# A change to a kernel

A Trainium2 kernel in raw Bass. Each change is traced through the code before it is run; then its result is given, and at the end why.

## The inputs

From the reference program:

~~~python
D_MODEL = 1024
BATCH = 1
SEQ = 512
DEPTH = 2
DEC_BATCH = 8
DEC_SEQ = 16
PAST_LEN = 256
CHUNK = 64
Q_BLOCK = 128
N_A = DEPTH // 2
N_B = DEPTH - N_A
SB_HEADS = 16
SB_HEAD_DIM = D_MODEL // SB_HEADS
SB_WIDTH = SB_HEADS * SB_HEAD_DIM
DA_HEADS = 8
DA_HEAD_DIM = D_MODEL // (2 * DA_HEADS)
DA_V_DIM = 2 * DA_HEAD_DIM
DA_WIDTH = DA_HEADS * DA_V_DIM
DA_QK_WIDTH = DA_HEADS * 2 * DA_HEAD_DIM
ROT_DIM = DA_HEAD_DIM // 4
ROPE_THETA = 500000.0
NORM_EPS = 1e-6
MASK_VALUE = -1e30
kernel_name = "yoco_stickbreak_diffattn_stream_step"
_drawn_inputs = setup_inputs
def setup_inputs(seed: int = 0) -> dict:
    key = jax.random.key(seed)
    ks = jax.random.split(key, 32)
    f32 = jnp.float32
    D = D_MODEL
    sd = D ** -0.5
    def nrm(k, shape, s=1.0):
        return jax.random.normal(k, shape, f32) * s
    def gain(k, shape):
        return 1.0 + 0.05 * jax.random.normal(k, shape, f32)
    return {
        "x_prompt": nrm(ks[0], (BATCH, SEQ, D)),
        "x_sample": nrm(ks[1], (DEC_BATCH, DEC_SEQ, D)),
        "c_prompt": nrm(ks[2], (BATCH, D)),
        "c_sample": nrm(ks[3], (DEC_BATCH, D)),
        "cache_a_k": nrm(ks[4], (N_A, DEC_BATCH, PAST_LEN, SB_HEADS, SB_HEAD_DIM)),
        "cache_a_v": nrm(ks[5], (N_A, DEC_BATCH, PAST_LEN, SB_HEADS, SB_HEAD_DIM)),
        "cache_b_k": nrm(ks[6], (DEC_BATCH, PAST_LEN, DA_HEADS, 2, DA_HEAD_DIM)),
        "cache_b_v": nrm(ks[7], (DEC_BATCH, PAST_LEN, DA_HEADS, DA_V_DIM)),
        "ln_pre_a": gain(ks[8], (N_A, D)),
        "ln_post_a": gain(ks[9], (N_A, D)),
        "mod_w_a": nrm(ks[10], (N_A, D, 3 * D), sd),
        "mod_b_a": nrm(ks[11], (N_A, 3 * D), 0.02),
        "w_in_a": nrm(ks[12], (N_A, D, 4 * SB_WIDTH), sd),
        "w_out_a": nrm(ks[13], (N_A, SB_WIDTH, D), SB_WIDTH ** -0.5),
        "ln_kv": gain(ks[14], (D,)),
        "mod_w_kv": nrm(ks[15], (D, 2 * D), sd),
        "mod_b_kv": nrm(ks[16], (2 * D,), 0.02),
        "w_kv_b": nrm(ks[17], (D, DA_QK_WIDTH + DA_WIDTH), sd),
        "ln_pre_b": gain(ks[18], (N_B, D)),
        "ln_post_b": gain(ks[19], (N_B, D)),
        "mod_w_b": nrm(ks[20], (N_B, D, 3 * D), sd),
        "mod_b_b": nrm(ks[21], (N_B, 3 * D), 0.02),
        "w_in_b": nrm(ks[22], (N_B, D, DA_QK_WIDTH + DA_WIDTH), sd),
        "w_out_b": nrm(ks[23], (N_B, DA_WIDTH, D), DA_WIDTH ** -0.5),
        "lambda_q1": nrm(ks[24], (N_B, DA_HEAD_DIM), 0.1),
        "lambda_k1": nrm(ks[25], (N_B, DA_HEAD_DIM), 0.1),
        "lambda_q2": nrm(ks[26], (N_B, DA_HEAD_DIM), 0.1),
        "lambda_k2": nrm(ks[27], (N_B, DA_HEAD_DIM), 0.1),
        "subln_b": gain(ks[28], (N_B, DA_V_DIM)),
    }
def setup_inputs(seed=0):
    import zlib
    import numpy as np
    out = dict(_drawn_inputs(seed))
    spreads = {}
    factors = {'mod_b_kv': 2.701, 'lambda_q1': 5.746, 'lambda_k1': 8.0}
    for name, (base, spread) in spreads.items():
        noise = np.random.default_rng([zlib.crc32(name.encode()), seed]).standard_normal(out[name].shape)
        drawn = base * np.exp(spread * noise) if base else spread * noise
        out[name] = __import__('jax').numpy.asarray(drawn.astype(out[name].dtype))
    for name, factor in factors.items():
        out[name] = (out[name] * factor).astype(out[name].dtype)
    return out
~~~

## The kernel

This version passes the check below. Parts that the changes do not touch are left out, as marked.

~~~python
import math
from contextlib import ExitStack
import numpy as np
import concourse.bass as bass
from concourse import mybir
from concourse.alu_op_type import AluOpType as ALU
F32 = mybir.dt.float32
BF16 = mybir.dt.bfloat16
F32R = mybir.dt.float32r
ACT = mybir.ActivationFunctionType
AX = mybir.AxisListType
P = 128
D = 1024
KT = D // P
SEQ = 512
NT = SEQ // P
NSEQ = 8
NEW = 16
TT = NT + 1
TOK = TT * P
# ... lines 21 to 23 left out
PAIRS = 8
HD = 64
NC = 512
ROWS = 1 + NSEQ
# ... lines 28 to 33 left out
HEAD = 8
# ... lines 35 to 68 left out
def build(nc, i, o):
    ctx = ExitStack()
    with ctx:
        def sb(name, shape, dt=F32):
            return ctx.enter_context(nc.sbuf_tensor(name, shape, dt))
        def sem(name):
            return ctx.enter_context(nc.semaphore(name))
# ... lines 76 to 83 left out
        X, RA, RB, RC, RD, KN = (region(20) for _ in range(6))
        X_r, RA_r = (rounded[:, 20 * KB * n:20 * KB * (n + 1)] for n in range(2))
        WR, RH = region(16), region(5)
        def tok(r):
            return r.rearrange("p (t n) -> p t n", t=TT)
        def feat(r):
            return r.rearrange("p (k n) -> p k n", k=KT)
        def sub(r, a, n):
            return r[:, int(a * KB):int(a * KB) + n]
        def cut(r, a, /, **dims):
            names = " ".join(dims)
            return sub(r, a, math.prod(dims.values())).rearrange(f"p ({names}) -> p {names}", **dims)
        hhl = sb("h_parts", [P, 2, KT, TOK], F32R)
        whl = sb("w_parts", [P, 2, 2, 2 * NC], F32R)
        hhi, hlo = hhl[:, 0], hhl[:, 1]
# ... lines 99 to 125 left out
        cT, cin = cut(RH, 0, k=KT, r=32), cut(RH, 1, k=KT, r=ROWS)
        lamv = cut(RH, 1.5, a=4, d=HD)
        mraw = [cut(r, a, k=2, n=2 * NC) for r, a in ((WR, 8), (RC, 0), (X, 0))]
        gvec = [[sub(X, 8 * l + 4 * b, D) for b in range(2)] for l in range(2)]
        def msum(m):
            return sub(RH, 3, NC) if m % 2 == 0 else sub(RC, 16, NC) if m < NF else sub(X, 16, NC)
        xh, h32a = tok(KN), feat(RB)
        kT, qT, v, knat, qnat = feat(RA), feat(RB), tok(RC), tok(RD), tok(KN)
        gT = [feat(RD), feat(RC)]
        xh2, hkv32, hb32 = tok(RC), feat(RD), feat(RB)
        kbT, qbT, vb, kbn, qbn, obuf = feat(RA), feat(RB), tok(RD), tok(KN), tok(X), tok(X)
        ysb = tok(KN)
        junk = [sub(RH, 2 * b, NC) for b in range(2)]
        AT = cut(KN, 0, h=2, j=NT, q=NC)
        beta, stay, ex = cut(X, 0, b=4, n=NC), cut(X, 8, b=4, n=NC), cut(X, 16, b=2, n=NC)
        pr, wT = cut(KN, 0, b=2, c=2, n=NC), cut(KN, 8, b=2, n=NC)
        def halves(r, k):
            return r[:, k:k + 4, 0:SEQ].rearrange("p (k c) n -> p k c n", c=2)
        kc = [cut(WR, 8, k=PK, c=2, n=NC), halves(kT, 0)]
        vc = [halves(kT, 4), cut(KN, 0, k=PK, c=2, n=NC)]
# ... lines 146 to 154 stand in the diff
        ktcb = [cut(KN, 8.5 * b, k=PAIRS, n=KEYS) for b in range(2)]
        qbb = cut(KN, 17, k=PAIRS, n=32)
        WTW = P + NEW
        swT = cut(KN, 18, k=3, n=WTW)
        gate0 = G[0][:, :, :].rearrange("p a n -> p (a n)")
        spr, cmat, osb = cut(gate0, 0, g=2, n=KEYS), cut(gate0, 3, g=2, n=P), cut(gate0, 4, b=4, n=2 * P)
        osq = qbT[:, 4:6, 0:SEQ]
        ps = [ctx.enter_context(nc.psum_tensor(f"bank{b}", [P, NC], F32)) for b in range(8)]
# ... lines 163 to 193 left out
        SL = 4
        A0, YA, B0, YB = 0, 6, 8, 14
# ... lines 196 to 199 left out
        for ci, (kind, _, _) in enumerate(chunks):
# ... lines 201 to 227 left out
        for ci in range(YA):
# ... lines 229 to 243 left out
        s_const, s_mask, s_c, s_vec, s_lam_in = (sem(n) for n in ("const_in", "mask_in", "c_in", "vectors_in", "lambda_in"))
        s_x = [sem(f"x_in{t}") for t in range(TT)]
        s_spread = sem("spread_rounded")
        s_maskb, s_silu_c, s_cz, s_lam, s_lamx = (sem(n) for n in (
            "masks_cast", "silu_c", "c_zeroed", "lambda_dots", "lambda_exp"))
        s_gb, s_first = sem("gate_vectors_in"), [sem(f"first_in{n}") for n in range(NF)]
        s_w, s_mw = [sem(f"weights_in{b}") for b in range(2)], [sem(f"mod_weights_in{b}") for b in range(2)]
        s_whi, s_wlo, s_wu = sem("w_high"), sem("w_low"), sem("w_slot_used")
        s_mu, s_macc, s_msum, s_mout, s_mdone = (sem(n) for n in (
            "mod_slot_used", "mod_first_summed", "mod_partial_read", "mod_out", "mod_read"))
        s_dve = sem("dve_chain")
        s_ss, s_sqrt, s_rstd, s_xh0, s_xh = (sem(n) for n in (
            "squares_summed", "sqrt_done", "rstd_ready", "normed_first", "normed_dve"))
        NORM_DVE = [NT] + list(range(NT))
        s_tr, s_trA, s_trV = sem("transposed"), sem("transposed_read_act"), sem("transposed_read_dve")
        s_pj, s_pjA, s_pjV = sem("projected"), sem("projected_read_act"), sem("projected_read_dve")
        s_hhi, s_hlo, s_hhs, s_hls = sem("h_high"), sem("h_low"), sem("h_high_samples"), sem("h_low_samples")
        s_stored = {n: sem("stored_" + n) for n in ("ak", "av", "bk", "bv")}
        s_rot = sem("rotated")
        s_yv, s_ysr, s_yr, s_x2, s_xr, s_xs, s_skv = (sem(n) for n in (
# ... lines 264 to 269 stand in the diff
            "z_ready", "sigmoids", "scanned", "a_ready", "t_ready", "at_ready", "o_ready", "o_read"))
        c_kt, c_krA, c_krV, c_q, c_z, c_sig, c_ex, c_mul, c_t, c_at, c_av, c_or, c_ot, c_od = (sem("c_" + n) for n in (
            "k_transposed", "k_read_act", "k_read_dve", "q_staged", "z_ready", "sigmoids", "scanned",
            "a_ready", "t_ready", "at_ready", "o_ready", "o_read", "o_transposed", "o_done"))
        c_k, c_v, c_vn = ([sem(f"c_{n}_in{b}") for b in range(2)] for n in ("k", "v", "vnew"))
        b_s, b_mx, b_nb, b_p, b_rc, b_c1, b_w, b_t, b_wt, b_o, b_or = (sem("b_" + n) for n in (
            "s_ready", "max", "neg_max", "p_ready", "reciprocal", "coefficient", "w_ready", "t_ready",
            "wt_ready", "o_ready", "o_read"))
        (d_kt, d_krA, d_krV, d_q, d_s, d_mx, d_nb, d_p, d_rc, d_rs, d_cm, d_wt, d_wtr, d_o, d_or) = (
            sem("d_" + n) for n in ("k_transposed", "k_read_act", "k_read_dve", "q_staged", "s_ready",
                                    "max", "neg_max", "p_ready", "reciprocal", "row_scale", "combiner", "wt_ready",
                                    "wt_read", "o_ready", "o_read"))
        d_k, d_v, d_vn, d_out = ([sem(f"d_{n}{b}") for b in range(2)] for n in ("k_in", "v_in", "vnew_in", "o_out"))
        s_osq, s_oss, s_ov, s_osr, s_og, s_oin, s_out = (sem(n) for n in (
# ... lines 284 to 321 left out
        def wait_group_read(eng, st, grp):
            wait_tr_read(eng, next(n for n, g in tr_of[st] if g == grp))
# ... lines 324 to 352 left out
        H_BASE = {"xa": 0, "ya": KT, "kv": 2 * KT, "b": 3 * KT, "yb": 4 * KT}
        h_src = {"xa": h32a, "ya": feat(RB), "kv": hkv32, "b": hb32, "yb": gT[1]}
        def split_ready(eng, name, k):
# ... lines 356 to 362 left out
            elif name == "ya":
                eng.wait_ge(s_gate, k + 1)
            elif name == "b":
                wait_slot_used(eng, SL * 11 + k // 2)
# ... lines 367 to 373 stand in the diff
        turned = [("k", 0, c) for c in range(4)]
        for s in range(NSEQ):
            turned += [("k", s + 1, c) for c in range(4)] if s + 1 < NSEQ else []
            turned += [("o", s - 1, 0)] if s else []
# ... lines 378 to 384 stand in the diff
        @block.sync
        def _(sp):
# ... lines 387 to 491 left out
            sp.wait_ge(c_z, HEAD + 2 * NSEQ)
# ... lines 493 to 535 left out
            sp.wait_ge(s_tr, tr_of["og"][-1][0] + 1)
# ... lines 537 to 540 left out
                sp.wait_ge(s_x2, TT + t + 1)
                sp.dma_start(out_p["y"][:, t, :] if t < NT else out_s["y"], x[:, t, :]).then_inc(s_out, 16)
            sp.wait_ge(s_out, 16 * TT)
# ... lines 544 to 550 stand in the diff
                zeros[0] += 1
                nc.gpsimd.memset(a, 0.0).then_inc(s_zero, 1)
                pool.wait_ge(s_zero, zeros[0])
            def store(name, src, ci):
                wait_chunk_read(pool, ci)
                pool.dma_start(out_p[name], src[:, 0:NT, :]).then_inc(s_stored[name], 16)
                pool.dma_start(out_s[name], src[:, NT, :]).then_inc(s_stored[name], 16)
            def stage_new(s, b, kt_src, q_src, kt_dst, q_dst, done, z_done):
                pool.wait_ge(z_done, s * 2 + HEAD)
                new = bass.ds(s * NEW + SEQ, NEW)
                copies = [(kt_dst[b][:, :, PAST:KEYS], kt_src[:, :, new]), (q_dst[0:HD, :, 0:NEW], q_src[0:HD, :, new]),
                          (q_dst[HD:P, :, NEW:32], q_src[HD:P, :, new])]
                for n, (dst, src) in enumerate(copies):
                    nc.gpsimd.tensor_copy(dst, src).then_inc(done, 1)
# ... lines 565 to 575 stand in the diff
            pool.wait_ge(s_tr, tr_of["kb"][-1][0] + 1)
            pool.wait_ge(s_stored["bk"], 32)
            zero(qbb)
# ... lines 579 to 581 left out
            def rows_out(s):
                q = s // 2 % 2
                pool.wait_ge(d_or, s + (HEAD + 2))
                for j in range(4):
                    heads = slice(2 * P * j, 2 * P * (j + 1))
                    pool.dma_start(o_rows[s:s + 2, :, heads].rearrange("s q n -> q s n"),
                                 osb[32 * j:32 * j + NEW, 2 * q:2 * q + 2]).then_inc(d_out[q], 16)
            for n in range(NSEQ):
                stage_new(n, n % 2, kbT, qbT, ktcb, qbb, d_q, d_s)
                if n % 2 and n > 1:
                    rows_out(n - 3)
# ... lines 593 to 599 stand in the diff
            act.dma_start(biasT[:, :, :], i["biasT"]).then_inc(s_vec, 16)
            act.wait_ge(s_c, 16)
            act.wait_ge(s_cz, 2)
# ... lines 603 to 610 left out
            def w_high(n):
                if n >= SL * len(chunks):
                    return
                act.wait_ge(s_w[n % 2], 16 * (n // 2 + 1))
                if n >= 2:
                    wait_slot_used(act, n - 2)
                nc.scalar.activation(whl[:, n % 2, 0, :], wraw[n % 2], ACT.Copy).then_inc(s_whi, 1)
            def h_high(name, k):
                split_ready(act, name, k)
                n = h_columns(name)
                nc.scalar.activation(hhi[:, k, n], h_src[name][:, k, n], ACT.Copy).then_inc(s_hhi, 1)
            def y_root(layer, t):
                act.wait_ge(s_yv, layer + 1)
                act.wait_ge(s_pjA, freed[(YA, YB)[layer] + 1, t][0][1])
                nc.scalar.activation(yvar[:, 2, t:t + 1], ysq[:, 1, t:t + 1], ACT.Sqrt, bias=yvar[:, 1, t:t + 1])\
                    .then_inc(s_ysr, 1)
            def y_square(ci, t):
                act.wait_ge(s_pj, TT * ci + tiles(ci).index(t) + 1)
# ... lines 629 to 646 left out
            def read(ci):
# ... lines 648 to 654 left out
                for t in range(TT):
                    for e, v_ in freed[ci, t]:
                        if e == "act":
                            act.wait_ge(s_pj, TT * ci + t + 1)
                            nc.scalar.activation(dst_of[kind][:, t, NC * (c % 2):NC * (c % 2 + 1)], ps[t][:, :],
                                                 ACT.Copy).then_inc(s_pjA, 1)
            def read_group(stage, idx, dst):
                n, grp = tr_of[stage][idx]
                if "act" in uses[n][0]:
                    act.wait_ge(s_tr, n + 1)
                    nc.scalar.activation(tr_dst(dst, grp), tr_bank(n, grp), ACT.Copy).then_inc(s_trA, 1)
            def g_high(l, p, b):
                act.wait_ge(s_gw[l][b], (p - b) * 8 + 16)
                act.wait_ge(s_g[l], p * 2 + (HEAD - 2))
                nc.scalar.activation(whl[:, b, 0, :], wraw[b], ACT.Copy).then_inc(s_ghi[l], 1)
# ... lines 670 to 703 left out
            def modulate(dst):
                for idx, (n, (kind, k)) in enumerate(tr_of["xb"]):
# ... lines 706 to 709 left out
                    h_high("kv", k)
                    if k in (2, 4):
                        w_high(SL * B0 + (2 if k == 2 else 3))
            act.wait_ge(s_stored["ak"], 32)
            def read_g(l, p, half):
                act.wait_ge(s_g[l], p * 2 + (HEAD + half + 1))
                nc.scalar.activation(gT[l][:, p, 320 * half:320 * (half + 1)], ps[7][:, 0:320], ACT.Copy).then_inc(s_gr[l], 1)
            act.wait_ge(s_mdone, task_end[NF + 3])
            def sig(p, u):
# ... lines 719 to 721 left out
                nc.scalar.activation(beta[:, u % 4, 0:w], ps[u % 4][:, 0:w], ACT.Sigmoid, scale=SCALE)
                nc.scalar.activation(stay[:, u % 4, 0:w], ps[u % 4][:, 0:w], ACT.Sigmoid, scale=-SCALE).then_inc(a_sig, 1)
            def read_at(p, u):
                h, q = UNITS[u]
                act.wait_ge(a_t, p * 8 + (HEAD + u + 1))
                if u == 0:
                    act.wait_ge(a_av, p + HEAD)
# ... lines 729 to 734 stand in the diff
                    read_at(p, u)
                    if u == 0 and more:
                        g_high(0, p + 1, 1 - b)
                read_g(0, p, 0)
                for u in range(4):
                    if more:
# ... lines 741 to 753 stand in the diff
                    nc.scalar.activation(ktcs[s % 2][:, 2 * c:2 * c + 2, 0:PAST],
                                         bank(("k", s, c))[:, :].rearrange("p (a n) -> p a n", a=2),
                                         ACT.Copy).then_inc(done, 1)
            def sig_s(s):
                for g in range(2):
                    act.wait_ge(c_z, s * 2 + (HEAD + g + 1))
                    act.wait_ge(c_t, s * 2 + (HEAD + g - 1))
                    nc.scalar.activation(sbeta[:, g, :], ps[2 + g][:, 0:KEYS], ACT.Sigmoid, scale=SCALE)
# ... lines 762 to 768 stand in the diff
                    act.wait_ge(c_t, s * 2 + (HEAD + g + 1))
# ... lines 770 to 779 stand in the diff
            act.wait_ge(a_t, HEAD + 8 * PAIRS)
            read_k(ktc, bank_a, c_kt, c_krA, 0)
            act.wait_ge(a_av, HEAD + PAIRS)
# ... lines 783 to 798 stand in the diff
            act.wait_ge(s_lam, 1)
            nc.scalar.activation(small[:, 2:4], small[:, 0:2], ACT.Exp).then_inc(s_lamx, 1)
            stream(B0, YB, SL, gates=1)
            act.wait_ge(s_stored["bk"], 32)
            def exps(p, u):
# ... lines 804 to 806 left out
                for c in range(2):
                    nc.scalar.activation(pr[:, u % 2, c, 0:w], ps[2 * (u % 2) + c][:, 0:w], ACT.Exp,
                                         bias=small[:, 16 + 4 * u + c:17 + 4 * u + c], scale=SCALE,
                                         accum_out=small[:, 32 + 4 * u + c:33 + 4 * u + c]).then_inc(b_p, 1)
            def read_wt(p, u):
# ... lines 812 to 814 left out
                nc.scalar.activation(wT[:, u % 2, 0:w], ps[4 + u % 2][:, 0:w], ACT.Copy).then_inc(b_wt, 1)
            def read_o(p, u):
                act.wait_ge(b_o, p * NT + (HEAD + u + 1))
                nc.scalar.activation(obuf[:, NT - 1 - u, bass.ts(p, P)], ps[6][:, 0:P], ACT.Copy,
                                     scale=small[:, 34 + 4 * u:35 + 4 * u]).then_inc(b_or, 1)
# ... lines 820 to 844 left out
            def exps_s(s):
                for g in range(2):
                    act.wait_ge(d_nb, s * 2 + (HEAD + g + 1))
                    act.wait_ge(d_wt, s + HEAD)
                    nc.scalar.activation(spr[:, g, :], ps[2 + g][:, 0:KEYS], ACT.Exp, bias=small[:, 18 + g:19 + g],
                                         scale=SCALE, accum_out=small[:, 20 + g:21 + g]).then_inc(d_p, 1)
            def squares(t):
                act.wait_ge(s_oss, t + HEAD)
                nc.scalar.activation(osq, obuf[:, t, :].rearrange("p (c n) -> p c n", c=2), ACT.Square).then_inc(s_osq, 1)
            def sample_b(s, b, more, tile=None, silus=()):
# ... lines 855 to 858 left out
                if s == NSEQ - 2:
                    act.wait_ge(s_gr[1], HEAD + 2 * PAIRS)
# ... lines 861 to 864 left out
                nc.scalar.activation(swT[0:NEW, 2, 0:P], ps[4][0:NEW, 2 * P:3 * P], ACT.Copy).then_inc(d_wtr, 1)
# ... lines 866 to 878 left out
                nc.scalar.activation(osb[:, s % 4], ps[5][:, 0:2 * P], ACT.Copy).then_inc(d_or, 1)
# ... lines 880 to 883 left out
            read_k(ktcb, bank_b, d_kt, d_krA, 0)
# ... lines 885 to 888 left out
            sample_b(NSEQ - 1, 1, False, silus=(1,))
            silu(1, 2)
            w_high(SL * YB + 1)
            silu(1, 3)
            h_high("yb", 1)
            silu(1, 4)
            h_high("yb", 2)
            for k in (5, 6, 7):
                silu(1, k)
            act.wait_ge(s_oin, 16)
            squares(NT)
            h_high("yb", 3)
            h_high("yb", 4)
# ... lines 902 to 911 stand in the diff
            chain = [0]
            def link(ins):
# ... lines 914 to 916 left out
            for s in (a_ex, a_mul, a_or, c_ex, c_mul, c_od, c_krV, b_mx, b_nb, b_rc, b_c1, b_w, d_mx, d_nb, d_rc, d_rs,
# ... lines 918 to 924 left out
            def normed(stage, dst, t, done, pos=None):
                a = TT * stage + t
                dve.wait_ge(s_rstd, (a if pos is None else pos) + 1)
                nc.vector.tensor_scalar(dst[:, t, :], x[:, t, :], rstd[:, a:a + 1], None, ALU.mult).then_inc(done, 1)
# ... lines 929 to 943 left out
            def finish_task(n):
# ... lines 945 to 956 left out
                elif c < 4:
# ... lines 958 to 961 left out
                    src = mod_bank(n)[:, 0:KT * ROWS].rearrange("p (f h r) -> p h f r", f=4, h=2)
                    if vi % 2 == 0:
                        nc.vector.tensor_tensor(split, src, bias, ALU.add).then_inc(s_mdone, 1)
                    else:
# ... lines 966 to 968 left out
                        nc.vector.tensor_tensor(dst, dst, ln, ALU.mult).then_inc(s_mdone, 1)
                else:
# ... lines 971 to 975 left out
                    nc.vector.tensor_tensor(dst, dst, gvec[layer][1][:, half], ALU.mult).then_inc(s_mdone, 1)
            def w_low(n):
                if n >= SL * len(chunks):
                    return
                dve.wait_ge(s_whi, n + 1)
                nc.vector.tensor_tensor(whl[:, n % 2, 1, :], wraw[n % 2], whl[:, n % 2, 0, :].bitcast(F32), ALU.subtract)\
                    .then_inc(s_wlo, 1)
            def h_low(name, k):
                dve.wait_ge(s_hhi, H_BASE[name] + k + 1)
                n = h_columns(name)
                nc.vector.tensor_tensor(hlo[:, k, n], h_src[name][:, k, n], hhi[:, k, n].bitcast(F32), ALU.subtract)\
                    .then_inc(s_hlo, 1)
            def y_bias(layer):
                dve.wait_ge(s_pjA, freed[(YA, YB)[layer], NT][0][1])
                nc.vector.tensor_scalar(yvar[:, 1, :], ysq[:, 0, :], EPS, None, ALU.add).then_inc(s_yv, 1)
            def y_gated(ci, t):
# ... lines 992 to 994 left out
                nc.vector.tensor_tensor(ysb[:, t, NC * c:NC * (c + 1)], ps[t][:, :], gate, ALU.mult).then_inc(s_pjV, 1)
            def y_end(layer):
# ... lines 997 to 1001 left out
                for pos, t in enumerate(order):
# ... lines 1003 to 1008 left out
                    nc.vector.scalar_tensor_tensor(x[:, t, :], ysb[:, t, :], yvar[:, 0, t:t + 1], x[:, t, :],
                                                   ALU.mult, ALU.add).then_inc(s_x2, 1)
# ... lines 1011 to 1031 left out
            def read_group(stage, idx, dst):
                n, grp = tr_of[stage][idx]
                if "dve" in uses[n][0]:
                    dve.wait_ge(s_tr, n + 1)
                    nc.vector.tensor_copy(tr_dst(dst, grp), tr_bank(n, grp)).then_inc(s_trV, 1)
# ... lines 1037 to 1070 left out
            def sample_affine(dst, n, j, vs):
# ... lines 1072 to 1074 left out
                src = ps[uses[n][1]][:, 0:P * w].rearrange("p (k s q) -> p k s q", k=w, q=NEW)
# ... lines 1076 to 1136 left out
            def scan(p, u):
                w = P * (UNITS[u][1] + 1)
                dve.wait_ge(a_sig, p * 8 + (HEAD + u + 1))
# ... lines 1140 to 1143 left out
            def mul(p, u):
# ... lines 1145 to 1147 left out
                nc.vector.tensor_tensor(b, b, ex[:, u % 2, 0:w - 1], ALU.mult).then_inc(a_mul, 1)
            def pair_a(p, b, more):
                mul(p, 3)
                for u in range(4):
                    scan(p, u + 4)
                    mul(p, u + 4)
                    if u == 0 and p:
                        read_v(p - 1)
                    if u == 1 and more:
                        g_low(0, p + 1, 1 - b)
                for u in range(4):
                    if more:
                        scan(p + 1, u)
                        if u < 3:
                            mul(p + 1, u)
            def read_v(p):
                dve.wait_ge(a_av, p + (HEAD + 1))
                nc.vector.tensor_copy(qT[:, p, 0:SEQ], ps[6][:, :]).then_inc(a_or, 1)
# ... lines 1166 to 1169 left out
            for p in range(PAIRS):
                pair_a(p, p % 2, p + 1 < PAIRS)
            dve.wait_ge(a_t, HEAD + 8 * PAIRS)
            def read_k(ktcs, bank, ready, done, s):
                for c in (1, 3):
                    dve.wait_ge(ready, HEAD + 4 * s + c + 1)
                    nc.vector.tensor_copy(ktcs[s % 2][:, 2 * c:2 * c + 2, 0:PAST],
                                          bank(("k", s, c))[:, :].rearrange("p (a n) -> p a n", a=2)).then_inc(done, 1)
            def scans_s(s):
                for g in range(2):
                    dve.wait_ge(c_sig, s * 2 + (HEAD + g + 1))
                    dve.wait_ge(c_mul, s * 2 + (HEAD + g - 1))
                    st = sstay[:, g, KEYS - 1:0:-1]
                    nc.vector.tensor_tensor_scan(sex[:, g, 0:KEYS - 1][:, ::-1], st, st, 1.0, ALU.mult, ALU.bypass)\
                        .then_inc(c_ex, 1)
                for g in range(2):
# ... lines 1186 to 1191 stand in the diff
                    rows = slice(HD * h, HD * (h + 1))
                    own = bank_a(("o", s, 0))[rows, 0:2 * P].rearrange("p (a n) -> p a n", a=PAIRS)[:, :, NEW * h:NEW * (h + 1)]
                    ins = nc.vector.tensor_copy(qT[rows, :, bass.ds(s * NEW + SEQ, NEW)], own)
                ins.then_inc(c_od, 1)
            for s in range(NSEQ):
                read_k(ktc, bank_a, c_kt, c_krV, s)
                if s == 0:
                    read_v(PAIRS - 1)
# ... lines 1200 to 1218 stand in the diff
                n, (kind, k) = tr_of["xb"][idx]
                dve.wait_ge(s_tr, n + 1)
                if kind == "p":
# ... lines 1222 to 1231 left out
            w_low(SL * B0)
            h_low("kv", 0)
            both(0)
            both(1)
            h_low("kv", 1)
            w_low(SL * B0 + 1)
# ... lines 1238 to 1253 left out
            def maxes(p, u):
# ... lines 1255 to 1262 left out
                nc.vector.tensor_scalar(nb, mx, -SCALE, None, ALU.mult).then_inc(b_nb, 1)
            def combine(p, u):
                w = P * (NT - u)
                l, r, c1 = 32 + 4 * u, 34 + 4 * u, 48 + u
                dve.wait_ge(b_p, p * (2 * NT) + (HEAD + 2 * u + 2))
                dve.wait_ge(b_or, p * NT + (HEAD + u + 1 - NT))
                nc.vector.reciprocal(small[:, r:r + 2], small[:, l:l + 2]).then_inc(b_rc, 1)
                dve.wait_ge(b_rc, p * NT + (HEAD + u + 1))
                nc.vector.scalar_tensor_tensor(small[:, c1:c1 + 1], small[:, l:l + 1], small[:, r + 1:r + 2], neglam[:, :],
                                               ALU.mult, ALU.mult).then_inc(b_c1, 1)
                dve.wait_ge(b_c1, p * NT + (HEAD + u + 1))
                nc.vector.scalar_tensor_tensor(pr[:, u % 2, 0, 0:w], pr[:, u % 2, 1, 0:w], small[:, c1:c1 + 1],
                                               pr[:, u % 2, 0, 0:w], ALU.mult, ALU.add).then_inc(b_w, 1)
# ... lines 1276 to 1300 left out
            def soft_s(s):
# ... lines 1302 to 1307 left out
                for g in range(2):
                    dve.wait_ge(d_p, s * 2 + (HEAD + g + 1))
# ... lines 1310 to 1314 left out
                    nc.vector.tensor_scalar(cmat[:, g, :], const[:, C_PAIR + P * g:C_PAIR + P * (g + 1)],
                                            small[:, 24 + g:25 + g], None, ALU.mult).then_inc(d_cm, 1)
            def head_sums(t):
                dve.wait_ge(s_osq, t + (HEAD + 1))
                out = osum[:, bass.ts(t, PAIRS)]
                nc.vector.tensor_reduce(out, osq.rearrange("p c (h e) -> p c h e", e=P), AX.X, ALU.add).then_inc(s_oss, 1)
            def head_variance(c0, c1):
                dve.wait_ge(s_oss, HEAD + c1)
                c = slice(PAIRS * c0, PAIRS * c1)
                nc.vector.tensor_scalar(osum[:, c], osum[:, c], 1.0 / P, EPS, ALU.mult, ALU.add).then_inc(s_ov, 1)
            def head_scale(n, c0, c1):
                c = slice(PAIRS * c0, PAIRS * c1)
                dve.wait_ge(s_osr, n)
                link(nc.vector.reciprocal(osum[:, c], osum[:, c]))
            def head_norm(t):
                o3 = obuf[:, t, :].rearrange("p (h e) -> p h e", h=PAIRS)
                rms = osum[:, PAIRS * t:PAIRS * (t + 1)].unsqueeze(2).to_broadcast([P, PAIRS, P])
                nc.vector.tensor_tensor(o3, o3, rms, ALU.mult).then_inc(s_og, 1)
# ... lines 1333 to 1339 stand in the diff
            dve.wait_ge(b_o, HEAD + NT * PAIRS - 1)
            for s in range(NSEQ):
# ... lines 1342 to 1354 left out
            og = tr_of["og"]
            gate_groups(og[0:1])
            w_low(SL * YB)
            h_low("yb", 0)
            gate_groups(og[1:2])
            gate_groups(og[2:3])
            h_low("yb", 1)
            w_low(SL * YB + 1)
            gate_groups(og[3:4])
            h_low("yb", 2)
            gate_groups(og[4:6])
            head_sums(NT)
            head_variance(NT, TT)
            h_low("yb", 3)
            gate_groups(og[6:7])
            head_scale(2, NT, TT)
            head_norm(NT)
# ... lines 1372 to 1381 stand in the diff
        @block.tensor
        def _(pe):
            for s in (a_z, a_t, a_av, c_kt, c_z, c_t, c_av, c_ot, b_s, b_t, b_o, d_kt, d_s, d_wt, d_o, *s_g):
# ... lines 1385 to 1438 left out
            def turn(stage, idx):
                src = tr_src[stage]
# ... lines 1441 to 1446 left out
                for b in range(PIECES[k][1] - PIECES[k][0] if kind == "q" else 4):
                    t, f = (b, k) if kind == "p" else (NT, PIECES[k][0] + b if kind == "q" else 4 * k + b)
                    if stage == "xa":
                        if idx == 1 and t == X_ORDER[-1]:
                            keep_warm(ps[0], 7)
                        pe.wait_ge(s_xh0, X_ORDER.index(t) + 1)
                    if stage == "og" and t == NT:
                        f = 2 * (f % 4) + f // 4
                    if stage == "xb":
                        pe.wait_ge(s_xh, NORM_DVE.index(t) + 1)
                    last = tp(ps[uses[n][1]][:, P * b:P * (b + 1)], src[:, t, P * f:P * (f + 1)], ident)
                last.then_inc(s_tr, 1)
            tr_src = {"xa": xh, "qa": qnat, "ka": knat, "xb": xh2, "kb": kbn, "q1b": qbn, "q2b": qbn, "og": obuf}
            natural_ready = {"qa": lambda: wait_chunk_read(pe, A0 + 1), "ka": lambda: wait_chunk_read(pe, A0 + 3),
                             "kb": lambda: pe.wait_ge(s_rot, 1), "q1b": lambda: pe.wait_ge(s_rot, 2)}
            def project(ci, name):
                steps = [(k, t) for k in range(KT) for t in range(TT)]
                if ci >= YA - 1:
                    if ci in (YA + 1, YB + 1):
                        order = tiles(ci)
                        steps[-4 * TT:] = [(k, t) for k0 in (4, 6) for t in order[:2] for k in (k0, k0 + 1)] \
# ... lines 1468 to 1473 stand in the diff
                    steps = early + late + steps[TT * KT // 2:]
# ... lines 1475 to 1480 stand in the diff
                        if what == "first":
                            first_mod(n_)
# ... lines 1483 to 1486 left out
                    if step == opens[k]:
                        if kk == 0:
                            pe.wait_ge(s_wlo, n + 1)
                        for stage, idx in beside.get((ci, k), []):
                            if idx == 0:
# ... lines 1492 to 1499 stand in the diff
                    tt = slice(P * t, P * (t + 1))
                    last = parts(ps[t][:, :], (hhi[:, k, tt], hlo[:, k, tt]), w, k == 0, k == KT - 1)
                    if k == KT - 1:
                        last.then_inc(s_pj, 1)
                    if step < ends[k]:
# ... lines 1505 to 1527 left out
            def gate(l, p, b, n):
# ... lines 1529 to 1531 left out
                if kq == 0:
                    pe.wait_ge(s_gr[l], p * 2 + (HEAD + half))
# ... lines 1534 to 1540 left out
            def scores_a(p, two):
                for u in (2 * two, 2 * two + 1):
                    h, q = UNITS[u]
                    rows, w = slice(HD * h, HD * (h + 1)), P * (q + 1)
                    pe.wait_ge(a_sig, p * 8 + (HEAD + u - 3))
# ... lines 1546 to 1550 left out
            def turn_a(p, u):
                h, q = UNITS[u]
                pe.wait_ge(a_mul, p * 8 + (HEAD + u + 1))
                pe.wait_ge(a_at, p * 8 + (HEAD + u - 1))
# ... lines 1555 to 1557 left out
            def values_a(p):
                pe.wait_ge(a_at, p * 8 + (HEAD + 8))
                pe.wait_ge(a_or, p + HEAD)
# ... lines 1561 to 1565 left out
            def pair_a(p, b, more):
                for u in range(8):
                    if u % 2 == 0 and u < 4:
                        scores_a(p, 2 + u // 2)
                    elif u % 2 == 0 and more:
                        scores_a(p + 1, u // 2 - 2)
                    if u == 0 and p:
                        values_a(p - 1)
                    turn_a(p, u)
                    gate(0, p, b, u)
# ... lines 1576 to 1578 left out
            for two in range(2):
                wait_read(pe, YA - 1, 2 * two)
                wait_read(pe, YA - 1, 2 * two + 1)
                scores_a(0, two)
            pe.wait_ge(s_mdone, len(tasks))
            wait_chunk_read(pe, YA - 1)
            for p in range(PAIRS):
                pair_a(p, p % 2, p + 1 < PAIRS)
            def turn_k(kcs, order_of, bank, done, k_in, pieces, ready, s, gates_read=None):
                pe.wait_ge(k_in[s % 2], 16 * pieces * (s // 2 + 1))
                for c in range(4):
# ... lines 1590 to 1599 left out
                    last.then_inc(ready, 1)
            def read_a(kind, s, c):
                if kind == "o":
                    pe.wait_ge(c_od, HEAD + s + 1)
                else:
                    pe.wait_ge((c_krA, c_krV)[c % 2], HEAD + 2 * s + c // 2 + 1)
            def read_b(kind, s, c):
                pe.wait_ge((d_krA, d_krV)[c % 2], HEAD + 2 * s + c // 2 + 1)
            def scores_s(s, ktcs, b, q, k_read, staged, ready, free, add_mask):
# ... lines 1609 to 1611 left out
                for g in range(2):
# ... lines 1613 to 1616 left out
                    if not add_mask:
                        last.then_inc(ready, 1)
                if add_mask:
                    for g in range(2):
                        mm(ps[2 + g][:, PAST:KEYS], identb, mask_new, start=False, stop=True, skip_group_check=True)\
                            .then_inc(ready, 1)
            def turn_o(s, b):
                pe.wait_ge(c_or, s + (HEAD + 1))
                read_a(*turned[turned.index(("o", s, 0)) - 3])
                for g in range(2):
                    last = tp(bank_a(("o", s, 0))[:, P * g:P * (g + 1)], so[:, b, P * g:P * (g + 1)], ident)
                last.then_inc(c_ot, 1)
            def sample_a(s, b, more, first=False):
                if more:
                    turn_k(kc, turned, bank_a, read_a, c_k, PK, c_kt, s + 1)
                if not first:
                    turn_o(s - 1, 1 - b)
                for g in range(2):
                    pe.wait_ge(c_mul, s * 2 + (HEAD + g + 1))
                    pe.wait_ge(c_at, s * 2 + (HEAD + g - 1))
                    for k in range(3):
                        w = P if k < 2 else NEW
                        last = tp(ps[4 + g][0:w, P * k:P * (k + 1)], sbeta[:, g, P * k:P * k + w], ident)
                    last.then_inc(c_t, 1)
                if more:
                    scores_s(s + 1, ktc, 1 - b, qb, (c_krA, c_krV), c_q, c_z, c_sig, True)
                pe.wait_ge(c_v[b], (s - b) * 16 + 32)
                pe.wait_ge(c_vn[b], (s - b) * 8 + 16)
                pe.wait_ge(c_or, s + HEAD)
                for k in range(3):
                    w = P if k < 2 else NEW
                    for g in range(2):
                        if k == 0:
                            pe.wait_ge(c_at, s * 2 + (HEAD + g + 1))
                        for j in range(4):
                            pair = slice(P * (4 * g + j), P * (4 * g + j + 1))
                            v_ = vc[b][:, k, g, P * j:P * (j + 1)] if k < 2 else vnew[b][0:NEW, pair]
                            last = mm(ps[6][32 * j:32 * j + 32, P * g:P * (g + 1)], sAT[0:w, g, k, 32 * j:32 * j + 32], v_,
                                      start=k == 0 and g == 0, stop=k == 2, skip_group_check=True)
                last.then_inc(c_av, 1)
            turn_k(kc, turned, bank_a, read_a, c_k, PK, c_kt, 0, gates_read=s_gr[0])
            values_a(PAIRS - 1)
            scores_s(0, ktc, 0, qb, (c_krA, c_krV), c_q, c_z, c_sig, True)
# ... lines 1660 to 1666 stand in the diff
            for ci in range(YA, B0):
                project(ci, "ya")
            turn("xb", 0)
# ... lines 1670 to 1675 left out
            def scores_b(p, u):
                q = NT - 1 - u
                w = P * (q + 1)
                pe.wait_ge(b_p, p * (2 * NT) + (HEAD + 2 * u - 2))
                for c in range(2):
                    rows = slice(HD * c, HD * (c + 1))
# ... lines 1682 to 1685 left out
            def turn_b(p, u):
                pe.wait_ge(b_w, p * NT + (HEAD + u + 1))
                pe.wait_ge(b_wt, p * NT + (HEAD + u - 1))
# ... lines 1689 to 1691 left out
            def values_b(p, u):
                pe.wait_ge(b_wt, p * NT + (HEAD + u + 1))
                pe.wait_ge(b_or, p * NT + (HEAD + u))
# ... lines 1695 to 1725 left out
            def sample_b(s, b, more):
# ... lines 1727 to 1729 left out
                pe.wait_ge(d_wtr, s + HEAD)
# ... lines 1731 to 1743 left out
                pe.wait_ge(d_wtr, s + (HEAD + 1))
                pe.wait_ge(d_or, s + HEAD)
# ... lines 1746 to 1758 left out
            pe.wait_ge(d_or, HEAD + NSEQ)
# ... lines 1760 to 1790 left out
~~~

## The check

Each version is built for the chip and then run in the instruction-level simulator with its race detector on. The run must end, and the outputs must be finite and agree with the reference within bounds. A version can fail by a data race, a semaphore race, a deadlock, NaN or inf, wrong values, a read of memory that it has not written, or a refusal by the build. The simulator fills memory that was never written with NaN and refuses most reads of bytes that still belong to an earlier tile.

## Change 1, to the kernel above

~~~diff
--- before.py
+++ after.py
@@ -146,9 +146,10 @@
         vnew = [sub(KN, 16, D), sub(RC, 16, D)]
         ktc = [cut(X, 8.5 * b, k=PAIRS, n=KEYS) for b in range(2)]
         qb = cut(X, 17, k=PAIRS, n=32)
-        so = cut(RH, 3, b=2, n=2 * P)
+        so = cut(RC, 10, b=2, n=2 * P)
+        gsig = sub(RH, 0, TOK)
         sbeta, sstay, sex = (cut(RC, 2.25 * b, g=2, n=KEYS) for b in range(3))
-        sAT = cut(RH, 0, g=2, k=3, n=P)
+        sAT = cut(RC, 7, g=2, k=3, n=P)
         kcb = [cut(WR, 8 * b, k=PK, c=2, n=NC) for b in range(2)]
         vcb = [halves(kbT, 4 * b) for b in range(2)]
         vnewb = [qbT[:, 2 * b:2 * b + 2, 0:SEQ] for b in range(2)]
@@ -264,6 +265,7 @@
             "y_variance", "y_sqrt", "y_rstd", "x_updated", "x_back", "x_spilled", "samples_kv"))
         s_gact, s_gate = sem("gate_silu"), sem("gated")
         s_zero = sem("zeroed")
+        a_gs, a_gg, s_gs = sem("a_gate_sigmoid"), sem("a_gate_silu"), sem("samples_gated")
         s_gw = [[sem(f"g_weights_in{l}{b}") for b in range(2)] for l in "ab"]
         s_ghi, s_glo, s_g, s_gr = ([sem(f"g_{n}_{l}") for l in "ab"] for n in ("w_high", "w_low", "projected", "read"))
         a_z, a_sig, a_ex, a_mul, a_t, a_at, a_av, a_or = (sem("a_" + n) for n in (
@@ -367,7 +369,7 @@
             else:
                 wait_group_read(eng, "og", ("p", k))
         def h_columns(name):
-            return slice(0, SEQ if name == "yb" else TOK)
+            return slice(0, SEQ if name in ("ya", "yb") else TOK)
         tr_out = {"ka": kT, "qa": qT, "kb": kbT, "q1b": qbT}
         def beside_slot(n):
             return [g for k in (2 * (n % SL), 2 * (n % SL) + 1) for g in beside.get((n // SL, k), []) if g[0] in tr_out]
@@ -378,7 +380,7 @@
         turned.append(("o", NSEQ - 1, 0))
         turned_b = [("k", s, c) for s in range(NSEQ) for c in range(4)]
         def bank_a(use):
-            return ps[(0, 1, 7)[turned.index(use) % 3]]
+            return ps[7] if use == turned[-1] else ps[(0, 1, 7)[turned.index(use) % 3]]
         def bank_b(use):
             return ps[(0, 1, 7)[turned_b.index(use) % 3]]
         block = ctx.enter_context(nc.Block())
@@ -544,7 +546,7 @@
             sp.wait_ge(s_stored["bk"], 32)
         @block.gpsimd
         def _(pool):
-            for s in (c_q, d_q):
+            for s in (c_q, d_q, a_gg):
                 pool.sem_inc(s, HEAD)
             zeros = [0]
             def zero(a):
@@ -565,11 +567,20 @@
                     pool.wait_ge(done, s * 3 + (HEAD + n + 1))
             store("ak", knat, 3)
             store("av", v, 5)
+            def gate_prompt(p):
+                pool.wait_ge(a_gs, HEAD + p + 1)
+                nc.gpsimd.tensor_tensor(gT[0][:, p, :], gT[0][:, p, :], gsig, ALU.mult).then_inc(a_gg, 1)
+                pool.wait_ge(a_gg, HEAD + p + 1)
+                pool.wait_ge(a_or, HEAD + p + 1)
+                nc.gpsimd.tensor_tensor(qT[:, p, 0:SEQ], qT[:, p, 0:SEQ], gT[0][:, p, 0:SEQ], ALU.mult).then_inc(s_gate, 1)
+            for p in range(PAIRS - 1):
+                gate_prompt(p)
             pool.wait_ge(a_t, HEAD + 8 * PAIRS)
             zero(qb)
-            with pool.Fori(0, NSEQ // 2) as it:
-                for b in range(2):
-                    stage_new(it * 2 + b, b, kT, qT, ktc, qb, c_q, c_z)
+            for s in range(NSEQ):
+                stage_new(s, s % 2, kT, qT, ktc, qb, c_q, c_z)
+                if s == 0:
+                    gate_prompt(PAIRS - 1)
             pool.wait_ge(s_rot, 1)
             store("bk", kbn, 9)
             store("bv", vb, 11)
@@ -593,7 +604,7 @@
             rows_out(NSEQ - 2)
         @block.scalar
         def _(act):
-            for s in (a_sig, a_at, c_sig, c_krA, c_at, c_or, b_p, b_wt, b_or, d_p, d_krA, d_wtr, d_or, s_osq,
+            for s in (a_gs, a_sig, a_at, c_sig, c_krA, c_at, c_or, b_p, b_wt, b_or, d_p, d_krA, d_wtr, d_or, s_osq,
                       *s_ghi, *s_gr):
                 act.sem_inc(s, HEAD)
             act.dma_start(lnT[:, :, :], i["lnT"]).then_inc(s_vec, 16)
@@ -729,6 +740,10 @@
                 nc.scalar.activation(AT[:, h, 0:q + 1, P * q:P * (q + 1)],
                                      ps[4 + u % 2][:, 0:P * (q + 1)].rearrange("p (j n) -> p j n", j=q + 1),
                                      ACT.Copy).then_inc(a_at, 1)
+            def gate_sig(p):
+                act.wait_ge(s_gr[0], p * 2 + (HEAD + 2))
+                act.wait_ge(a_gg, p + HEAD)
+                nc.scalar.activation(gsig, gT[0][:, p, :], ACT.Sigmoid).then_inc(a_gs, 1)
             def pair_a(p, b, more):
                 for u in range(4):
                     sig(p, u + 4)
@@ -741,13 +756,11 @@
                         sig(p + 1, u)
                     read_at(p, u + 4)
                 read_g(0, p, 1)
+                gate_sig(p)
             for u in range(4):
                 sig(0, u)
-            with act.Fori(0, PAIRS // 2 - 1) as it:
-                for b in range(2):
-                    pair_a(it * 2 + b, b, True)
-            pair_a(PAIRS - 2, 0, True)
-            pair_a(PAIRS - 1, 1, False)
+            for p in range(PAIRS):
+                pair_a(p, p % 2, p + 1 < PAIRS)
             def read_k(ktcs, bank, ready, done, s):
                 for c in (0, 2):
                     act.wait_ge(ready, HEAD + 4 * s + c + 1)
@@ -762,7 +775,12 @@
                     nc.scalar.activation(sstay[:, g, :], ps[2 + g][:, 0:KEYS], ACT.Sigmoid, scale=-SCALE).then_inc(c_sig, 1)
             def silu(l, k):
                 nc.scalar.activation(gT[l][:, k, :], gT[l][:, k, :], ACT.Silu).then_inc(s_gact, 1)
-            def sample_a(s, b, more, silus=()):
+            def split_samples(src, ready):
+                for j in range(2):
+                    ready(j)
+                    part = (slice(None), slice(4 * j, 4 * j + 4), slice(SEQ, TOK))
+                    nc.scalar.activation(hhi[part], src[part], ACT.Copy).then_inc(s_hhs, 1)
+            def sample_a(s, b, more):
                 if more:
                     read_k(ktc, bank_a, c_kt, c_krA, s + 1)
                 for g in range(2):
@@ -770,10 +788,9 @@
                     act.wait_ge(c_av, s + HEAD)
                     nc.scalar.activation(sAT[:, g, 0:2, :], ps[4 + g][:, 0:2 * P].rearrange("p (k n) -> p k n", k=2), ACT.Copy)
                     nc.scalar.activation(sAT[0:NEW, g, 2, :], ps[4 + g][0:NEW, 2 * P:3 * P], ACT.Copy).then_inc(c_at, 1)
-                for k in silus:
-                    silu(0, k)
                 if more:
                     sig_s(s + 1)
+                    h_high("ya", s)
                 act.wait_ge(c_av, s + (HEAD + 1))
                 act.wait_ge(c_ot, s + (HEAD - 1))
                 nc.scalar.activation(so[:, b], ps[6][:, 0:2 * P], ACT.Copy).then_inc(c_or, 1)
@@ -783,16 +800,14 @@
             act.wait_ge(s_stored["av"], 32)
             sig_s(0)
             for s in range(NSEQ - 1):
+                if s == 4:
+                    w_high(SL * YA)
+                if s == 6:
+                    w_high(SL * YA + 1)
                 sample_a(s, s % 2, True)
-            act.wait_ge(s_gr[0], HEAD + 2 * PAIRS)
-            w_high(SL * YA)
-            sample_a(NSEQ - 1, 1, False, silus=(0, 1))
-            h_high("ya", 0)
-            w_high(SL * YA + 1)
-            for k in range(2, KT):
-                silu(0, k)
-                h_high("ya", k - 1)
+            sample_a(NSEQ - 1, 1, False)
             h_high("ya", KT - 1)
+            split_samples(feat(RB), lambda j: act.wait_ge(s_gs, j + 1))
             stream(YA, B0, split=2)
             modulate(hkv32)
             act.wait_ge(s_xs, 16 * TT)
@@ -902,10 +917,7 @@
             head_root(slice(NT * PAIRS, TT * PAIRS), 2)
             for k in (5, 6, 7):
                 h_high("yb", k)
-            for j in range(2):
-                wait_group_read(act, "og", ("s", j))
-                part = (slice(None), slice(4 * j, 4 * j + 4), slice(SEQ, TOK))
-                nc.scalar.activation(hhi[part], gT[1][part], ACT.Copy).then_inc(s_hhs, 1)
+            split_samples(gT[1], lambda j: wait_group_read(act, "og", ("s", j)))
             stream(YB, len(chunks), 2)
         @block.vector
         def _(dve):
@@ -1186,6 +1198,11 @@
                     dve.wait_ge(c_ex, s * 2 + (HEAD + g + 1))
                     bt = sbeta[:, g, 0:KEYS - 1]
                     nc.vector.tensor_tensor(bt, bt, sex[:, g, 0:KEYS - 1], ALU.mult).then_inc(c_mul, 1)
+            def sample_low(src, n):
+                for j in range(2):
+                    dve.wait_ge(s_hhs, 2 * n + j + 1)
+                    part = (slice(None), slice(4 * j, 4 * j + 4), slice(SEQ, TOK))
+                    nc.vector.tensor_tensor(hlo[part], src[part], hhi[part].bitcast(F32), ALU.subtract).then_inc(s_hls, 1)
             def take_o(s):
                 dve.wait_ge(c_ot, s + (HEAD + 1))
                 for h in range(2):
@@ -1200,19 +1217,20 @@
                 if s > 1:
                     take_o(s - 2)
                 scans_s(s)
+                if s:
+                    h_low("ya", s - 1)
+                if s == 5:
+                    w_low(SL * YA)
+                if s == 7:
+                    w_low(SL * YA + 1)
             take_o(NSEQ - 2)
-            w_low(SL * YA)
             take_o(NSEQ - 1)
             dve.wait_ge(c_od, HEAD + NSEQ)
-            for k in range(KT):
-                dve.wait_ge(s_gact, k + 1)
-                nc.vector.tensor_tensor(qT[:, k, :], qT[:, k, :], gT[0][:, k, :], ALU.mult).then_inc(s_gate, 1)
-                if k >= 2:
-                    h_low("ya", k - 1)
-                if k == 0:
-                    h_low("ya", 0)
-                if k == 1:
-                    w_low(SL * YA + 1)
+            dve.wait_ge(a_gg, HEAD + KT)
+            for j in range(2):
+                part = (slice(None), slice(4 * j, 4 * j + 4), slice(SEQ, TOK))
+                nc.vector.tensor_tensor(qT[part], qT[part], gT[0][part], ALU.mult).then_inc(s_gs, 1)
+            sample_low(qT, 0)
             h_low("ya", KT - 1)
             stream(YA, B0, split=2)
             def both(idx):
@@ -1333,7 +1351,7 @@
             def gate_groups(groups):
                 for n, grp in groups:
                     dve.wait_ge(s_tr, n + 1)
-                    dve.wait_ge(s_gact, KT + (KT if grp[0] == "s" else grp[1] + 1))
+                    dve.wait_ge(s_gact, KT if grp[0] == "s" else grp[1] + 1)
                     nc.vector.scalar_tensor_tensor(tr_dst(gT[1], grp), tr_bank(n, grp), subs[:, 0:1], tr_dst(gT[1], grp),
                                                    ALU.mult, ALU.mult).then_inc(s_trV, 1)
             dve.wait_ge(b_t, HEAD + NT * PAIRS)
@@ -1372,10 +1390,7 @@
             gate_groups(og[7:8])
             h_low("yb", 4)
             gate_groups(og[8:10])
-            for j in range(2):
-                dve.wait_ge(s_hhs, j + 1)
-                part = (slice(None), slice(4 * j, 4 * j + 4), slice(SEQ, TOK))
-                nc.vector.tensor_tensor(hlo[part], gT[1][part], hhi[part].bitcast(F32), ALU.subtract).then_inc(s_hls, 1)
+            sample_low(gT[1], 1)
             for k in (5, 6, 7):
                 h_low("yb", k)
             stream(YB, len(chunks), 2)
@@ -1468,6 +1483,8 @@
                             + [(k, t) for t in order[2:] for k in range(4, KT)]
                     else:
                         steps[-2 * TT:] = [(k, t) for t in range(TT) for k in (KT - 2, KT - 1)]
+                if ci == YA:
+                    steps = [(k, t) for k in range(2) for t in range(NT)] + [(0, NT), (1, NT)] + steps[2 * TT:]
                 if ci == YB:
                     late = [(k, NT) for k in range(KT // 2)]
                     early = [(k, t) for k in range(KT // 2) for t in range(NT)]
@@ -1475,6 +1492,8 @@
                 opens = {k: steps.index(next(st for st in steps if st[0] == k)) for k in range(KT)}
                 ends = {k: max(n for n, st in enumerate(steps) if st[0] == k) for k in range(KT)}
                 for step, (k, t) in enumerate(steps):
+                    if (ci, step) == (YA, NT - 1):
+                        turn_o(NSEQ - 1, 1)
                     s, kk = divmod(k, 2)
                     n = SL * ci + s
                     for what, n_ in start_steps.get((k, t), []) if ci == A0 else []:
@@ -1492,8 +1511,8 @@
                                 natural_ready[stage]()
                             turn(stage, idx)
                         pe.wait_ge(s_hlo, H_BASE[name] + k + 1)
-                    if t == NT and name == "yb":
-                        pe.wait_ge(s_hls, k // 4 + 1)
+                    if t == NT and name in ("ya", "yb"):
+                        pe.wait_ge(s_hls, (2 if name == "yb" else 0) + k // 4 + 1)
                     if k == 0 and ci:
                         wait_read(pe, ci - 1, t)
                     w = [whl[:, n % 2, a, :].rearrange("p (k n) -> p k n", k=2)[:, kk, :] for a in range(2)]
@@ -1660,7 +1679,6 @@
             pe.wait_ge(a_or, HEAD + PAIRS)
             for s in range(NSEQ):
                 sample_a(s, s % 2, s + 1 < NSEQ, first=s == 0)
-            turn_o(NSEQ - 1, 1)
             pe.wait_ge(c_at, HEAD + 2 * NSEQ)
             pe.wait_ge(c_krA, HEAD + 2 * NSEQ)
             pe.wait_ge(c_krV, HEAD + 2 * NSEQ)
~~~

### Trace

1. Hunks in order.
- `so` moves from RH 3 to RC 10, `sAT` from RH 0 to RC 7, and new `gsig` is RH 0 with TOK floats.
- New semaphores are `a_gs`, `a_gg`, `s_gs`.
- `h_columns("ya")` narrows to SEQ.
- `bank_a` sends `turned[-1]` to `ps[7]`.
- Pool gains `gate_prompt` and an unrolled `stage_new` loop.
- Scalar gains `gate_sig` and `split_samples`, moves `h_high("ya", s)` and `w_high(SL * YA)` into the sample loop, and drops the A silus and a wait on `s_gr[0]`.
- Vector gains `sample_low`, early `h_low("ya", s - 1)` and `w_low`, and a sample gate with `s_gs`.
- `gate_groups` drops the KT offset on `s_gact`.
- Tensor reorders the YA steps, waits `s_hls` for "ya", and issues `turn_o(NSEQ - 1, 1)` at YA step 3 instead of before the projections.

2. Do the moved buffers overlap live data? With 256 floats to the KB, `sbeta, sstay, sex` each hold 544 floats at RC 0, 2.25 and 4.5, ending at 6.625. `sAT` has 768 floats, RC 7 to 10. `so` has 512 floats, RC 10 to 12. `vnew[1]` starts at RC 16. The older tenant is `v = tok(RC)`, read by `values_a` and by the store. Scalar executes `act.wait_ge(a_av, HEAD + PAIRS)` and `act.wait_ge(s_stored["av"], 32)` before `sig_s(0)`, so both readers are finished. The next tenant `xh2` follows the YA layer, and `turn_o(7)` precedes all but three of its steps. No overlap.

3. `gsig` covers RH 0 to 2.5 KB, over `cT`, `cin`, `lamv` and `junk`. `gate_sig(0)` waits `s_gr[0]` at HEAD+2. Those reads follow gate matmuls that PE issues after `pe.wait_ge(s_mdone, len(tasks))`, which frees `cT`. The lambda dots' code is left out, so their place is not visible. Reuse between pairs: `act.wait_ge(a_gg, p + HEAD)` holds pair p until Pool has multiplied pair p-1. At p=0 that is HEAD, at p=7 HEAD+7. Safe apart from the unseen dots.

4. Pool operands: `gT[0]`, `gsig` and `qT` are all SBUF, so the ban on GpSimd touching PSUM is not involved. The second multiply reads what the first wrote, and `pool.wait_ge(a_gg, HEAD + p + 1)` stands between. `a_or` at HEAD+p+1 follows `read_v(p)`, which writes the same `qT` columns.

5. Can the loops block? `h_high("ya", 0)` in `sample_a(0)` needs `s_gate` 1, given by `gate_prompt(0)`, needing `a_or` HEAD+1 from Vector in pair 1. For s=6 it needs `s_gate` 7, and `gate_prompt(6)` precedes `zero(qb)`. `gate_prompt(7)` follows `stage_new(0)`. It needs `a_or` HEAD+8, which `read_v(PAIRS - 1)` gives at Vector s=0. `h_high("ya", KT - 1)` comes after the loop and needs `s_gate` 8. No cycle.

6. Weight slots: `w_high(24)` runs before `sample_a(4)`, and `w_low(24)` at Vector s=5. `w_high(25)` runs before `sample_a(6)`, and `w_low(25)` at s=7. The removed wait on `s_gr[0]` at HEAD+16 stood before `w_high(SL * YA)`, whose write of `whl` must follow the gate matmuls. `gate_sig(7)` waits `s_gr[0] >= 7*2 + HEAD + 2`, the same value, earlier on the same engine. Covered. The same wait shows that the gate matmuls have finished with `hhi`, so early `h_high` is safe there.

7. Sample columns: Vector waits `a_gg` HEAD+8 and `c_od` HEAD+8, multiplies both halves, and raises `s_gs` to 1 and 2. Scalar splits and raises `s_hhs` to 1 and 2, and `sample_low(qT, 0)` raises `s_hls` to 1 and 2. PE waits 1 for k<4 and 2 for k>=4. For "yb" the values become 3 and 4, matching `sample_low(gT[1], 1)`. The first t=NT step of YA is step 8, after `turn_o(7)` at step 3, so the dependence through `take_o(7)` does not close on itself. `s_gact` now has eight increments fewer, and `gate_groups` dropped exactly KT.

8. Now the bank change. `turned` starts with four k entries (0 to 3). s=0 adds four. s=1 to 6 add five each, giving 38 entries, the last being o5 at index 37. s=7 adds o6 at index 38, and the append puts o7 at 39. By the modulo, k7 c3 at 36 is `ps[0]`, o5 is `ps[1]`, o6 is `ps[7]`, and o7 would be `ps[0]`. The new line places o7 in `ps[7]`, the bank of o6.

9. What does `turn_o(7, 1)` wait on? `pe.wait_ge(c_or, HEAD + 8)` and `read_a(*turned[39 - 3])`. Entry 36 is ("k", 7, 3), giving `c_krV >= HEAD + 16`. That guards the old bank 0. The last reader of `ps[7]` is `take_o(6)`, whose completion is `c_od >= HEAD + 7`. Nothing in `turn_o` asks for it.

10. Is it ordered indirectly? Vector's end of the loop is: s=7 `read_k`, `take_o(5)`, `scans_s(7)` raising `c_mul` to HEAD+16, `h_low("ya", 6)`, `w_low(25)`, then `take_o(6)`. PE's latest Vector waits before YA step 3 are as follows.
- `c_mul` HEAD+16 in `sample_a(7)`: before `take_o(6)`.
- `c_krV` HEAD+16: from `read_k(7)`, earlier.
- `s_wlo` 25 at step 0: `w_low(24)`, at s=5.
- `s_hlo` for k=0: `h_low("ya", 0)`, at s=1.
- k=1 opens at step 4, after the turn, and again needs only `h_low("ya", 1)`.

Through Scalar, `c_or` HEAD+8 needs `c_av` HEAD+8 and `c_ot` HEAD+6, both from PE. Scalar waits nowhere on `c_od` here. The printed lines before the projection are only `c_at`, `c_krA`, `c_krV`. `wait_read(pe, YA - 1, t)` concerns the earlier chunk's banks.

11. Did the earlier version have the order? There o7 used `ps[0]`, whose former use was entry 36, so the wait matched. Projection also started only after Vector work behind `take_o(7)`. Both protections are gone. What of `ps[1]`, written at YA step 1 and last used by o5? `take_o(5)` precedes `scans_s(7)`, whose `c_mul` PE has waited for, and Vector is strict FIFO, so that bank is ordered.

12. Result for bank 7: PE writes `ps[7][:, 0:256]` at `turn_o(7)` while Vector's `tensor_copy` pair in `take_o(6)` reads `own` from the same columns. No semaphore chain connects them. The Trainium skill's PSUM page says that a TensorE write and a VectorE access of one bank and quadrant at once is a collision, to be guarded by semaphore. In time, Vector must still do one `h_low` and one `w_low` before `take_o(6)`, while PE runs the transposes, 24 value matmuls and three projection steps. The read may well land first, but nothing enforces it.

13. Weighing: space, legality, counts and progress all close on printed lines, apart from the unseen lambda dots. The missing wait for `c_od` HEAD+7 before the write of `ps[7]` remains. A detector that goes by ordering should report it at the end of the A samples; one that needs real overlap could miss it. The forecast is a data race on PSUM bank 7.

Verdict before the run: it fails with a data race (chance of passing: 17 in 100).

### Result

The version failed with a data race.

~~~text
PsumBankConflict: PSUM bank conflict (core 0): PE WRITE(bank7) and the earlier DVE READ(bank7) both use PSUM bank 7, partitions 0-31, and nothing orders them: the earlier instruction is DVE instruction #352 and engine PE is only synchronized with DVE instructions through #349.
Prior Instruction I-3250 : DVE TensorCopy wait:S[c_o_transposed]>=15 out=[dt.float32@arena_set+10848:[[36096, 64], [640, 8], [1, 16]]] in=[dt.float32@bank7_set:[[512, 64], [32, 8], [1, 16]]] 
Current Instruction I-7175 :  PE Matmult wait:S[c_k_read_dve]>=24 out=[dt.float32@bank7_set:[[512, 128], [1, 128]]] in=[dt.float32@const_set:[[749, 128], [1, 128]], dt.float32@arena_set+18176:[[36096, 128], [1, 128]]] start_tensor_calc=True stop_tensor_calc=True is_transpose=True tile_size=(128, 128) tile_position=(0, 0) 
~~~

## Trying a fix

Steps 8 to 12 found it: DVE #352, waiting `c_ot` 15, is `take_o(6)` reading bank 7; the PE transpose, waiting `c_krV` 24, is `turn_o(7)`. The repair needs `c_od` HEAD+7 before that turn, keeping its new bank and place.

~~~diff
--- before.py
+++ after.py
@@ -1494,4 +1494,5 @@
                 for step, (k, t) in enumerate(steps):
                     if (ci, step) == (YA, NT - 1):
+                        pe.wait_ge(c_od, HEAD + NSEQ - 1)
                         turn_o(NSEQ - 1, 1)
                     s, kk = divmod(k, 2)
~~~

`take_o(6)` raises `c_od` to HEAD+7 after both bank reads, so the wait orders them before the transpose. The eighth increment follows `turn_o(7)`, hence the wait. `take_o(6)` itself needs `turn_o(6)`, `h_high("ya", 6)` and `w_high(25)`, none of which needs YA's projections, so no cycle shows. The risk is a second fault hidden behind this one, such as `gsig` over `lamv` or a left-out user of the moved buffers; a pass is likelier. Chance of passing: 78 in 100.

The patched version passed the check.

The run confirms that the one added wait removes the reported conflict and that no other fault stops the check; the patched version was not run on a chip. It cures the fault: the transposes into bank 7 now start after both copies of `take_o(6)`. Given up is the freedom of `turn_o(7)` and YA steps 3 to 7 to overlap `h_low("ya", 6)`, `w_low(25)` and `take_o(6)`; step 8 already waited on `s_hls`, which follows `take_o(7)`. That `w_high(25)` needs no YA projection rests on the left-out `wait_slot_used` and weight loads; the patched run ended, which bears it out. The wait could also stand inside `turn_o`, for its last call.

## Why change 1 failed

The deciding rule is that a bank's next writer must be ordered after the reader of its last tenant. The PSUM page of the Trainium skill says that colliding reads return wrong data. Before the change, the look-back of three in `turn_o` named the last tenant of o7's bank. On a chip the copy of o6 could come back wrong if the two overlap (not run), and a write landing first would also lose o6.

The trace in hindsight. Steps 8 to 10 decided it and hold: the 40-entry list, the stale wait for entry 36, and the absence of any `c_od` wait that covers o6 before the transposes. The result settles step 13's doubt whether the detector needs real overlap: it reported missing order. The patched version's pass shows that step 3's open place, the left-out lambda dots under `gsig`, did not fail the check. Steps 3 and 6 rested partly on left-out gate and lambda code, and step 10 on a left-out `wait_read`. So step 13 was wrong that all but the lambda dots closed on printed lines.

To carry over. When one use in a rotation of PSUM banks is moved to another bank, recompute which earlier use last held that bank and check that the writer is ordered after that use's reader, by a wait of its own or through a chain of others, since a fixed look-back distance no longer names it.
